# A change to a kernel

A Trainium2 kernel in raw Bass. Each change is traced through the code before it is run; then its result is given, and at the end why.

## The inputs

From the reference program:

~~~python
D_MODEL = 1024
BATCH = 1
SEQ = 256
DEPTH = 1
RET_WIDTH = D_MODEL
RET_HEADS = 8
RET_HEAD_DIM = RET_WIDTH // RET_HEADS
RET_CHUNK = 128
ROPE_BASE = 10000.0
LRU_WIDTH = D_MODEL
LRU_BLOCKS = 8
LRU_BLOCK_DIM = LRU_WIDTH // LRU_BLOCKS
LRU_C = 8.0
CONV_WIDTH = 4
MIX_WIDTH = RET_WIDTH + LRU_WIDTH
IN_SPLITS = (RET_WIDTH, 2 * RET_WIDTH, 3 * RET_WIDTH, 4 * RET_WIDTH, 4 * RET_WIDTH + LRU_WIDTH)
IN_WIDTH = 4 * RET_WIDTH + 2 * LRU_WIDTH
NORM_EPS = 1e-6
DEPTH_2 = 2
CTX_LEN = 256
GRID_W = 64
N_BRANCH = 3
BRANCH_W = D_MODEL // 2
HEAD_DIM = 64
ML_HEADS = 4
ML_HEAD_DIM = BRANCH_W // ML_HEADS
ML_CHUNK = 64
GQA_HEADS = BRANCH_W // HEAD_DIM
GQA_KV_HEADS = 2
GQA_GROUP = GQA_HEADS // GQA_KV_HEADS
NA_HEADS = BRANCH_W // HEAD_DIM
NA_WIN_R = 8
NA_WIN_C = 16
Q_BLOCK = 128
ROPE_THETA = 10000.0
FFN_DIM = ((8 * D_MODEL // 3 + 127) // 128) * 128
CONV_K = 3
EPS = 1e-6
IN_SPLITS_2 = tuple(sum(IN_SIZES[:i + 1]) for i in range(len(IN_SIZES) - 1))
def setup_inputs(seed=0):
    out = dict(first_inputs(seed))
    for name, value in second_inputs(seed + 1).items():
        if name != "x":
            out[name + "_2"] = value
    return out
def setup_inputs(seed=0):
    import zlib
    import numpy as np
    out = dict(_drawn_inputs(seed))
    spreads = {}
    factors = {'conv_b': 2.829,
     'gate_a_b': 34.225,
     'gate_x_b': 23.445,
     'g_post_ffn_2': 2.762,
     'g_ml_out_2': 3.097,
     'g_q_2': 8.0,
     'g_k_2': 8.0,
     'na_rpb_2': 25.557,
     'conv_b_2': 5.458}
    for name, (base, spread) in spreads.items():
        noise = np.random.default_rng([zlib.crc32(name.encode()), seed]).standard_normal(out[name].shape)
        drawn = base * np.exp(spread * noise) if base else spread * noise
        out[name] = jnp.asarray(drawn.astype(out[name].dtype))
    for name, factor in factors.items():
        out[name] = (out[name] * factor).astype(out[name].dtype)
    return out
~~~

## The kernel

This version passes the check below. Parts that the changes do not touch are left out, as marked.

~~~python
from contextlib import ExitStack
import numpy as np
import concourse.bass as bass
from concourse import mybir
F32 = mybir.dt.float32
F32R = mybir.dt.float32r
ACT = mybir.ActivationFunctionType
ALU = mybir.AluOpType
AX = mybir.AxisListType
P = 128
D = 1024
KD = D // P
# ... lines 13 to 15 left out
COLS = 512
# ... lines 17 to 20 left out
MOD_CHUNKS = 6 * D // COLS
# ... lines 22 to 98 left out
def build(nc, wst, x_in, ctx_in, vec_in, tab_in, rot_in, decay_in, gatew_in, rowg_in, gout_in, bias_in, out, plan,
# ... lines 100 to 105 left out
    resid = [sb("resid_c", [P, NT, D], 0), sb("resid_x", [P, NT, D], 8 * KB)]
    hT_hi = sb("hT_hi", [P, KD, TT], 16 * KB, F32R)
    hT_lo = sb("hT_lo", [P, KD, TT], 32 * KB, F32R)
    w_raw = sb("w_raw", [P, RING, KP * COLS], 48 * KB)
    w_hi = sb("w_hi", [P, RING, KP, COLS], 64 * KB, F32R)
    w_lo = sb("w_lo", [P, RING, KP, COLS], 80 * KB, F32R)
# ... lines 112 to 124 left out
    v1 = sb("v1", [P, NT, D], R + 48 * KB)
    sg = sb("sg", [P, NT, D], R + 56 * KB)
# ... lines 127 to 131 left out
    xn1 = sb("xn1", [P, NT, D], R + 32 * KB)
    xt_tmp = sb("xt_tmp", [P, KD, T], R + 48 * KB)
    onrm = sb("onrm", [P, 2, T], 40 * KB)
    gout_row = sb("gout_row", [P, D], R + 64 * KB)
    S = R
    xn = sb("xn", [P, 2 * NT, D], S)
    o_mix = sb("o_mix", [P, 2 * NT, D], S)
# ... lines 139 to 161 left out
    o_ffn = sb("o_ffn", [P, 2 * NT, D], 16 * KB)
# ... lines 163 to 173 left out
    mrow = small("mrow", [P, 2, COLS])
# ... lines 175 to 189 left out
    gain_mix = sb("gain_mix", [P, 2, D], R + 56.0625 * KB)
    gain_ffn = sb("gain_ffn", [P, 2, D], rows_at)
    junk_mix = sb("junk_mix", [P, 4, COLS], R + 48.0625 * KB)
    junk_ffn = sb("junk_ffn", [P, 4, COLS], 32 * KB)
# ... lines 194 to 199 left out
    bank = [es.enter_context(nc.psum_tensor(f"bank{b}", [P, 512], F32)) for b in range(8)]
# ... lines 201 to 215 left out
        def next(self, key):
            self.n += 1
            plan[(self.name, key)] = (self.name, self.n)
            return self.sem, 1
# ... lines 220 to 267 left out
    post_ms = Counter("post_ms")
# ... lines 269 to 288 left out
    stat_ready = Counter("stat_ready")
# ... lines 290 to 298 left out
    def take(pe, key, pool="rot"):
# ... lines 300 to 311 left out
    def psum(key):
        return bank[plan.get(("bank", key), (0, 1))[0]]
    def filled_at(key):
        kind, b, n, _ = plan.get(("filled", key), ("bank", 0, 1, 0))
        return bank_filled[b] if kind == "bank" else piece_used, n
# ... lines 317 to 320 left out
        last = l == LAYERS - 1
# ... lines 322 to 332 left out
    class Steps:
# ... lines 334 to 336 left out
        def next(self):
            return self.tell(self.chain, self.chain.n)
        def tell(self, counter, key):
            inc = counter.next(key)
            self.at = counter.name, counter.n
            return inc
        def drain(self, key):
            b, n = plan.get(("bank", key), (0, 1))
            self.at = f"bank_drained{b}", n
            return bank_drained[b], 1
        def last(self):
            return by_name[self.at[0]], self.at[1]
        def mark(self, counter, key):
            plan[(counter.name, key)] = self.at
    A, W = Steps("act_chain"), Steps("dve_chain")
    with nc.Block() as block:
# ... lines 353 to 382 left out
        def _(pe):
# ... lines 384 to 433 left out
            def gemm_tok(key, tts, x_hi, x_lo, tiles=KD, cols=COLS, at=0, **more):
# ... lines 435 to 778 left out
        def _(act):
# ... lines 780 to 791 left out
            def mod_rows(l, c):
                ahead(("mod", l, c))
                act.wait_ge(*filled_at(("mod", l, c)))
                if c >= 2:
                    act.wait_ge(*filled_at(("modT", l, c - 2)))
                a.activation(mrow[0:4, c % 2, :], psum(("mod", l, c))[0:4, :], ACT.Copy).then_inc(*A.drain(("mod", l, c)))
# ... lines 798 to 804 left out
            a.activation(rs[:, 0:2], ss[:, 0:2], ACT.Sqrt, scale=1.0 / D, bias=eps[:]).then_inc(*A.tell(root_ready, "b1"))
# ... lines 806 to 815 left out
            for g in range(KD // 2):
                ahead(("xT", g))
                act.wait_ge(*filled_at(("xT", g)))
                ps = psum(("xT", g))
                for j in range(2):
                    k = 2 * g + j
                    a.activation(xt_tmp[:, k, :], ps[:, j * T:(j + 1) * T], ACT.Copy, scale=V("norm_in_g", k))\
                        .then_inc(*(A.drain(("xT", g)) if j else A.next()))
# ... lines 824 to 826 left out
            for c in range(12):
                for g in range(2):
                    key = (("in", c), g)
                    if c < 2:
                        ahead(key)
                        act.wait_ge(*filled_at(key))
                        b = 4 * c + 2 * g
                        a.activation(xlT[:, b:b + 2, 3:T + 3], psum(key)[:].rearrange("p (b t) -> p b t", b=2), ACT.Copy)\
                            .then_inc(*A.drain(key))
                    elif c < 4:
                        ahead(key)
                        act.wait_ge(*filled_at(key))
                        b = 4 * (c - 2) + 2 * g
                        a.activation(glT[:, b:b + 2, :], psum(key)[:].rearrange("p (b t) -> p b t", b=2), ACT.Silu)\
                            .then_inc(*A.drain(key))
                    elif c >= 8:
                        ahead(key)
                        act.wait_ge(*filled_at(key))
                        dst = v1 if c < 10 else sg
                        a.activation(dst[:, g, (c % 2) * COLS:(c % 2 + 1) * COLS], psum(key)[:],
                                     ACT.Copy if c < 10 else ACT.Silu).then_inc(*A.drain(key))
# ... lines 848 to 866 left out
                if 4 <= c < 8:
                    for n in (2 * (c - 4), 2 * (c - 4) + 1):
                        key = ("gate", n)
                        ahead(key)
                        act.wait_ge(*filled_at(key))
                        a.activation(lru_r[:, n, :], psum(key)[:, 0:T], ACT.Sigmoid, bias=V("gate_a_b", n))\
                            .then_inc(*A.next())
                        a.activation(lru_i[:, n, :], psum(key)[:, T:2 * T], ACT.Sigmoid, bias=V("gate_x_b", n))\
                            .then_inc(*A.drain(key))
            for h in range(HEADS + 2):
                if h == HEADS:
                    ahead(("ry", HEADS - 1))
                    act.wait_ge(*filled_at(("ry", HEADS - 1)))
# ... lines 880 to 886 left out
                if h >= 1:
                    ahead(("ry", h - 1))
                    act.wait_ge(*filled_at(("ry", h - 1)))
# ... lines 890 to 896 left out
            for t in range(NT):
                a.activation(v1[:, t, :], resid[0][:, t, :], ACT.Square, accum_out=ss[:, 56 + t:57 + t]).then_inc(*A.next())
                act.wait_ge(*A.last())
                a.activation(rs[:, 56 + t:57 + t], ss[:, 56 + t:57 + t], ACT.Sqrt, scale=1.0 / D, bias=eps[:])\
                    .then_inc(*A.tell(root_ready, (0, "mix", t)))
            for t in range(NT):
# ... lines 903 to 906 left out
                a.activation(rs[:, t:t + 1], ss[:, t:t + 1], ACT.Sqrt, scale=1.0 / D, bias=eps[:])\
                    .then_inc(*A.tell(root_ready, ("b1out", t)))
            def norm_root(l, which, t):
# ... lines 910 to 912 left out
                a.activation(rs[:, 56 + t:57 + t], ss[:, 56 + t:57 + t], ACT.Sqrt, scale=1.0 / D, bias=eps[:])\
# ... lines 914 to 920 left out
            def output(l, which, w, tts, o, junk, gains, nxt):
                for c in range(2):
                    for g, t in enumerate(tts):
                        key = ((w, l, c), g)
                        ahead(key)
                        act.wait_ge(*filled_at(key))
                        if c == 0:
                            if which == "mix" and g == 0:
                                act.wait_ge(*merged_ready.at((l, KD - 1)))
                            a.activation(o[:, t, 0:COLS], psum(key)[:], ACT.Copy).then_inc(*A.next())
                        act.wait_ge(*A.last())
                        a.activation(junk[:, t, :], psum(key)[:], ACT.Square, accum_out=ss[:, 8 + 2 * t + c:9 + 2 * t + c])\
                            .then_inc(*(A.tell(stat_ready, (l, which, t)) if c else A.drain(key)))
                        if c:
                            act.wait_ge(*post_ms.at((l, which, t)))
                            a.activation(rs[:, 4 + t:5 + t], ss[:, 24 + t:25 + t], ACT.Sqrt, scale=1.0 / D, bias=eps[:])\
# ... lines 937 to 942 left out
                    if c == 0:
                        if which == "ffn":
                            act.wait_ge(*fT_ready.at((l, FB // 2 - 1)))
                        for s in sorted({t // 2 for t in tts}):
                            for half in range(2):
                                key = ("spread", l, which, s, half)
                                ahead(key)
                                act.wait_ge(*filled_at(key))
                                a.activation(gains[:, s, half * COLS:(half + 1) * COLS], psum(key)[:], ACT.Copy)\
                                    .then_inc(*A.drain(key))
                        A.mark(gain_ready, (l, which))
            for l in range(LAYERS):
# ... lines 955 to 964 left out
                def slots(keys, evacuate, tiles=KD, beside=None):
                    for p in range(tiles // KP):
                        for g, key in enumerate(keys):
                            if p == tiles // KP - 1:
                                ahead(key)
                                act.wait_ge(*filled_at(key))
# ... lines 971 to 973 left out
                def evac_T(key, dst, func=ACT.Copy, scale=1.0, nt=None, beside=None):
                    nt = nt or nq
                    per = 512 // nt
                    def evacuate(g, key):
                        a.activation(dst[:, g * per:(g + 1) * per, TT - nt:TT],
                                     psum(key)[:].rearrange("p (b t) -> p b t", b=per), func, scale=scale)\
                            .then_inc(*A.drain(key))
                    slots([(key, g) for g in range(4 // per)], evacuate, beside=beside)
                def evac_tok(key, ts, out_of, func=ACT.Copy, beside=None):
                    def evacuate(g, key):
                        dst, src = out_of(ts[g], psum(key))
                        a.activation(dst, src, func).then_inc(*A.drain(key))
                    slots([(key, g) for g in range(len(ts))], evacuate, beside=beside)
                def attention(kind, q_, prob):
                    units = [(h, t) for h in range(AH) for t in q_tts]
                    n = len(units)
                    def exponential(u):
# ... lines 991 to 996 left out
                        if u >= 4:
                            act.wait_ge(*filled_at((kind, "t", l, *units[u - 4])))
                        act.wait_ge(*neg_max.at((kind, l, h, t)))
                        a.activation(prob[:, u % 4, 0:nk], psum((kind, "s", l, h, t))[:, 0:nk], ACT.Exp,
                                     bias=att[:, u % 4, 0:1], accum_out=att[:, u % 4, 1:2])\
                            .then_inc(*A.drain((kind, "s", l, h, t)))
                        A.mark(exp_done, (kind, l, h, t))
                    def turned(u):
                        h, t = units[u]
                        if u >= 2:
                            hh, tt_ = units[u - 2]
                            if hh % 2 == 1 and tt_ == q_tts[-1]:
                                act.wait_ge(*filled_at((kind, "o", l, hh // 2)))
# ... lines 1010 to 1013 left out
                        act.wait_ge(*filled_at((kind, "t", l, h, t)))
                        a.activation(probT[:, u % 2, 0:nk], psum((kind, "t", l, h, t))[:, 0:nk], ACT.Copy)\
                            .then_inc(*A.drain((kind, "t", l, h, t)))
                    def output(u):
                        h, t = units[u]
                        if h % 2 == 1 and t == q_tts[-1]:
                            key = (kind, "o", l, h // 2)
                            ahead(key)
                            act.wait_ge(*filled_at(key))
                            a.activation(q_[:, h // 2, t0:TT], psum(key)[:, t0:TT], ACT.Copy).then_inc(*A.drain(key))
# ... lines 1024 to 1034 left out
                for g in range(2):
                    key = (("kv", l), g)
                    ahead(key)
                    act.wait_ge(*filled_at(key))
                    v_ = psum(key)[:].rearrange("p (t c) -> p t c", t=2)
                    a.activation(ak[:, 2 * g:2 * g + 2, :], v_[:, :, 0:P], ACT.Copy).then_inc(*A.tell(ak_raw, (l, g)))
                    a.activation(av[:, 2 * g:2 * g + 2, :], v_[:, :, P:T], ACT.Copy).then_inc(*A.drain(key))
                key = ("gates", l)
                ahead(key)
                act.wait_ge(*filled_at(key))
# ... lines 1045 to 1047 left out
                a.activation(rows[0:G, 1, :], psum(key)[64:64 + G, :], ACT.Identity, bias=V(f"f_bias{l}")[0:G])\
                    .then_inc(*A.drain(key))
# ... lines 1050 to 1057 left out
                for g, t in enumerate(q_tts):
                    key = (("aq", l), g)
                    ahead(key)
                    act.wait_ge(*filled_at(key))
                    a.activation(aq[:, t, :], psum(key)[:], ACT.Copy).then_inc(*A.drain(key))
# ... lines 1063 to 1067 left out
                for j in range(4):
                    key = ("gqT", l, j)
                    ahead(key)
                    act.wait_ge(*filled_at(key))
                    a.activation(gqT[:, j, t0:TT], psum(key)[:, t0:TT], ACT.Copy).then_inc(*A.drain(key))
                for j in range(2):
                    key = ("gkT", l, j)
                    ahead(key)
                    act.wait_ge(*filled_at(key))
                    a.activation(gkT[:, j, :], psum(key)[:], ACT.Copy).then_inc(*A.drain(key))
# ... lines 1078 to 1107 left out
                for h in range(MH):
                    key = ("my", l, h)
                    ahead(key)
                    act.wait_ge(*filled_at(key))
# ... lines 1112 to 1115 left out
                def merge(b, beside=None):
                    per = 512 // nq
                    for half in range(2):
                        def gate(g, key):
# ... lines 1120 to 1123 left out
                            a.activation(ptmp[:, g * per:(g + 1) * per, t0:TT],
                                         psum(key)[:].rearrange("p (b t) -> p b t", b=per), ACT.Sigmoid)\
                                .then_inc(*A.drain(key))
# ... lines 1127 to 1132 left out
                        if half == 1 and b < 2:
# ... lines 1134 to 1136 left out
                            act.wait_ge(*filled_at((("br", l, b, 1), 4 // per - 1)))
# ... lines 1138 to 1154 left out
                for c in range(FB // 2 + lag):
                    if c < FB // 2:
                        for g in range(4 // per):
                            key = (("up", l, c), g)
                            ahead(key)
                            act.wait_ge(*filled_at(key))
# ... lines 1161 to 1183 left out
        def _(dve):
# ... lines 1185 to 1210 left out
            def mod_cols(l, c):
                key = ("modT", l, c)
                dve.wait_ge(*filled_at(key))
                b = V(f"b_mod{l}", 4 * c, 4).unsqueeze(2).to_broadcast([P, 4, 2])
                v.tensor_tensor(modT[:, l, 4 * c:4 * c + 4, :], psum(key)[:, 0:8].rearrange("p (j s) -> p j s", s=2), b,
                                ALU.add).then_inc(*W.drain(key))
            def rotate(key, dst, b, rotated, tk):
                dve.wait_ge(*filled_at(key))
# ... lines 1219 to 1223 left out
                v.tensor_tensor(dst[:, b:b + 2, :], ps, rot[:, 0, :].unsqueeze(1).to_broadcast([P, 2, T]), ALU.mult)\
                    .then_inc(*W.drain(key))
# ... lines 1226 to 1273 left out
            def ret_decay(h):
                key = ("rs", h)
                dve.wait_ge(*filled_at(key))
                ps = psum(key)
                if h >= 2:
                    dve.wait_ge(*filled_at(("ro", h - 2)))
                v.tensor_tensor(sT[:, h % 2, 0:T], ps[:, 0:T], decay[:, h, :], ALU.mult).then_inc(*W.next())
                v.tensor_tensor(sT[:, h % 2, T:T + P], ps[:, T:T + P], decay[:, h, 0:P], ALU.mult).then_inc(*W.drain(key))
            def ret_stats(h):
                key = ("ro", h)
                dve.wait_ge(*filled_at(key))
# ... lines 1285 to 1291 left out
            def ret_norm(h):
# ... lines 1293 to 1300 left out
                if h >= 2:
                    dve.wait_ge(*filled_at(("ry", h - 2)))
                for t in range(NT):
                    v.tensor_scalar(onrm[:, h % 2, t * P:(t + 1) * P], ps[:, t * P:(t + 1) * P], mu[:, t:t + 1],
                                    bnst[:, 2 + h % 2, 2 + t:3 + t], ALU.subtract, ALU.mult)\
                        .then_inc(*(W.drain(key) if t == NT - 1 else W.next()))
                dve.wait_ge(*W.last())
                o = onrm[:, h % 2, :].rearrange("p (t c) -> p t c", t=NT)
                v.tensor_tensor(o, o, sg[:, :, h * P:(h + 1) * P], ALU.mult).then_inc(*W.tell(ret_y, h))
            def ret_lo(h):
                dve.wait_ge(*ret_hi.at(h))
                v.tensor_tensor(mix_lo[:, h, :], psum(("ry", h))[:, 0:T], mix_hi[:, h, :].bitcast(F32), ALU.subtract)\
                    .then_inc(*W.drain(("ry", h)))
            for c in (10, 11):
                for g in range(2):
                    dve.wait_ge(*drained_at((("in", c), g)))
            ret_decay(0)
            for h in range(HEADS):
                if h + 1 < HEADS:
                    ret_decay(h + 1)
                ret_norm(h)
                if h >= 1:
                    ret_lo(h - 1)
            ret_lo(HEADS - 1)
            for c in MODS_RET:
                mod_cols(0, c)
            for c in range(2):
                for t in range(NT):
                    key = (("out", c), t)
                    dve.wait_ge(*filled_at(key))
                    r = resid[1][:, t, c * COLS:(c + 1) * COLS]
                    v.tensor_tensor(r, psum(key)[:], r, ALU.add).then_inc(*W.drain(key))
                    if c == 0:
                        continue
                    W.mark(h1_ready, t)
                    if t == 0:
                        dve.wait_ge(gout_loaded, 16)
                    dve.wait_ge(*root_ready.at(("b1out", t)))
                    v.reciprocal(rs[:, 2 + t:3 + t], rs[:, t:t + 1]).then_inc(*W.next())
                    dve.wait_ge(*W.last())
                    v.scalar_tensor_tensor(resid[1][:, t, :], resid[1][:, t, :], rs[:, 2 + t:3 + t], gout_row[:],
                                           ALU.mult, ALU.mult).then_inc(*W.tell(resid_ready, (0, "mix", 2 + t)))
            def norm_gains(l, which):
                o = 0 if which == "mix" else 3
                pre = V(f"g_pre_{which}{l}", 0, KD)
                dve.wait_ge(*W.last())
                v.tensor_scalar(scol[:], modT[:, l, 8 * (o + 1):8 * (o + 2), :], 1.0, None, ALU.add).then_inc(*W.next())
                dve.wait_ge(*W.last())
                v.tensor_tensor(scol[:], scol[:], pre.unsqueeze(2).to_broadcast([P, KD, 2]), ALU.mult).then_inc(*W.next())
                g_post = V(f"g_post_{which}{l}", 0, KD)
                v.tensor_tensor(gcol[:], modT[:, l, 8 * (o + 2):8 * (o + 3), :], g_post.unsqueeze(2).to_broadcast([P, KD, 2]),
                                ALU.mult).then_inc(*W.tell(gcol_ready, (l, which)))
            def norm_tile(l, which, t):
                dve.wait_ge(*root_ready.at((l, which, t)))
                v.reciprocal(ss[:, 4 + t:5 + t], rs[:, 56 + t:57 + t]).then_inc(*W.next())
                dve.wait_ge(*W.last())
                v.tensor_scalar(xn[:, t, :], resid[t // 2][:, t % 2, :], ss[:, 4 + t:5 + t], None, ALU.mult)\
                    .then_inc(*W.tell(xn_ready, (l, which, t)))
            def norm(l, which, tts):
                o = 0 if which == "mix" else 3
                t0 = tts[0] * P
                for k in range(KD):
                    key = ("nT", l, which, k)
                    dve.wait_ge(*filled_at(key))
                    if k >= 4:
                        dve.wait_ge(*hT_hi_ready.at((l, which, k - 4)))
                    parts = [(1, T, TT)] if t0 else [(0, 0, T), (1, T, TT)]
                    for n, (s, u0, u1) in enumerate(parts):
                        v.tensor_scalar(ptmp[:, k % 4, u0:u1], psum(key)[:, u0:u1], scol[:, k, 1 - s:2 - s],
                                        modT[:, l, 8 * o + k, 1 - s:2 - s], ALU.mult, ALU.add)\
                            .then_inc(*(W.drain(key) if n == len(parts) - 1 else W.next()))
                    W.mark(hT_tmp_ready, (l, which, k))
                    if k:
                        norm_lo(l, which, k - 1, t0)
                norm_lo(l, which, KD - 1, t0)
            def norm_lo(l, which, k, t0):
                dve.wait_ge(*hT_hi_ready.at((l, which, k)))
                v.tensor_tensor(hT_lo[:, k, t0:TT], ptmp[:, k % 4, t0:TT], hT_hi[:, k, t0:TT].bitcast(F32), ALU.subtract)\
                    .then_inc(*W.tell(hT_ready, (l, which, k)))
            def post(l, which, w, tts, o, gains, nxt):
                dve.wait_ge(*gain_ready.at((l, which)))
                if nxt is not None:
                    norm_gains(*nxt)
                for g, t in enumerate(tts):
                    dve.wait_ge(*drained_at(((w, l, 0), g)))
                    v.tensor_tensor(o[:, t, 0:COLS], o[:, t, 0:COLS], gains[:, t // 2, 0:COLS], ALU.mult).then_inc(*W.next())
# ... lines 1387 to 1395 stand in the diff
                    r = resid[t // 2][:, t % 2, :]
                    v.scalar_tensor_tensor(r, o[:, t, :], ss[:, 28 + t:29 + t], r, ALU.mult, ALU.add)\
                        .then_inc(*W.tell(resid_ready, (*(nxt or ("end",)), t)))
                    if nxt is not None:
                        norm_tile(*nxt, t)
            for l in range(LAYERS):
                last = l == LAYERS - 1
                tts = list(range(4))
                q_tts = [2, 3] if last else tts
                t0 = q_tts[0] * P
                nq = TT - t0
                lag, conv_cols = ffn_lag(l)
                sets = [1] if last else [0, 1]
                G = GATE_ROWS
                if l == 0:
                    norm_gains(0, "mix")
                    for t in tts:
                        norm_tile(0, "mix", t)
                norm(l, "mix", tts)
                sq = gprob[:, 0, :]
                if last:
                    v.memset(ss[:, 8:24], 1.0).then_inc(*W.next())
                for g, t in enumerate(q_tts):
                    dve.wait_ge(*drained_at((("aq", l), g)))
                    dve.wait_ge(*W.last())
                    v.tensor_tensor(sq, aq[:, t, :], aq[:, t, :], ALU.mult).then_inc(*W.next())
                    dve.wait_ge(*W.last())
                    v.tensor_reduce(ss[:, 8 + 8 * t:16 + 8 * t], sq.rearrange("p (h d) -> p h d", h=AH), AX.X, ALU.add)\
                        .then_inc(*W.next())
                sq = gprob[:, 1, :]
                dve.wait_ge(*ak_raw.at((l, 1)))
                v.tensor_tensor(sq, ak[:].rearrange("p t c -> p (t c)"), ak[:].rearrange("p t c -> p (t c)"), ALU.mult)\
                    .then_inc(*W.next())
                dve.wait_ge(*W.last())
                v.tensor_reduce(ss[:, 40:48], sq.rearrange("p (h d) -> p h d", h=AH), AX.X, ALU.add).then_inc(*W.next())
                dve.wait_ge(*W.last())
                v.tensor_scalar(ss[:, 8:48], ss[:, 8:48], 1.0 / HD, EPS, ALU.mult, ALU.add).then_inc(*W.tell(qk_ss, l))
                dve.wait_ge(*qk_root.at(l))
                v.reciprocal(ss[:, 8:48], rs[:, 8:48]).then_inc(*W.next())
                dve.wait_ge(*W.last())
                v.tensor_scalar(ss[:, 8:40], ss[:, 8:40], float(HD) ** -0.5, None, ALU.mult).then_inc(*W.next())
                dve.wait_ge(*W.last())
                def heads(a_, n, ts, col, which):
                    t1 = ts[-1] + 1
                    heads_of = a_[:, ts[0]:t1, :].rearrange("p t (h d) -> p (t h) d", h=n)
                    m = n * len(ts)
                    v.tensor_tensor(heads_of, heads_of,
                                    ss[:, col + n * ts[0]:col + n * t1].unsqueeze(2).to_broadcast([P, m, HD]), ALU.mult)\
                        .then_inc(*W.next())
                    dve.wait_ge(*W.last())
                    v.tensor_tensor(heads_of, heads_of, rowg[:, l, which, :].unsqueeze(1).to_broadcast([P, m, HD]), ALU.mult)\
                        .then_inc(*W.next())
                    dve.wait_ge(*W.last())
                    for t in (2, 3):
                        s_ = tab[:, TAT["rope_sin"] + (t - 2) * HD:TAT["rope_sin"] + (t - 1) * HD]
                        q5 = a_[:, t, :].rearrange("p (h a b i) -> p h a b i", h=n, a=2, b=2)
                        t5 = gprob[:, t - 2, 0:n * HD].rearrange("p (h a b i) -> p h a b i", h=n, a=2, b=2)
                        s5 = s_.rearrange("p (a b i) -> p a b i", a=2, b=2)
                        for b in range(2):
                            v.tensor_tensor(t5[:, :, :, b, :], q5[:, :, :, 1 - b, :],
                                            s5[:, :, b, :].unsqueeze(1).to_broadcast([P, n, 2, 16]), ALU.mult)\
                                .then_inc(*W.next())
                    dve.wait_ge(*W.last())
                    image = a_[:, 2:4, :].rearrange("p t (h d) -> p t h d", h=n)
                    cos = tab[:, TAT["rope_cos"]:TAT["rope_cos"] + 2 * HD].rearrange("p (t d) -> p t d", t=2)
                    v.tensor_tensor(image, image, cos.unsqueeze(2).to_broadcast([P, 2, n, HD]), ALU.mult).then_inc(*W.next())
                    dve.wait_ge(*W.last())
                    v.tensor_tensor(a_[:, 2:4, :], a_[:, 2:4, :], gprob[:, 0:2, 0:n * HD], ALU.add).then_inc(*W.next())
                    dve.wait_ge(*W.last())
                def load_bias(h):
                    s = h % 4
                    dve.wait_ge(bias_loaded[s], 16 * (2 * l + h // 4 + 1))
                    b_ = nbias[:, s, :, :]
                    v.tensor_tensor(b_, b_, tab[:, TAT["window"]:TAT["window"] + GRID].unsqueeze(1).to_broadcast([P, 6, GRID]),
                                    ALU.add).then_inc(*W.next())
                def attention(kind, prob):
                    units = [(h, t) for h in range(AH) for t in q_tts]
                    n_ = len(units)
                    if kind == "na":
                        for h in range(AH // 2):
                            load_bias(h)
                        dve.wait_ge(*W.last())
                    def maxes(u):
# ... lines 1479 to 1482 left out
                        dve.wait_ge(*filled_at(key))
# ... lines 1484 to 1511 left out
                for t in q_tts:
                    W.mark(aq_ready, (l, t))
# ... lines 1514 to 1518 left out
                for t in tts:
                    W.mark(ak_ready, (l, t))
# ... lines 1521 to 1567 left out
                dve.wait_ge(*filled_at(key))
                v.tensor_copy(acol[:].rearrange("p t j g -> p (t j g)"), psum(key)[:, 0:8 * G]).then_inc(*W.drain(key))
                W.mark(acol_ready, l)
# ... lines 1571 to 1573 left out
                def ml_exponents(h, d, s):
                    mask = tab[:, TAT["causal"]:TAT["causal"] + P] if d == 0 else tab[:, TAT["anticausal"]:TAT["anticausal"] + P]
                    key = ("mb", l, h, d)
                    dve.wait_ge(*filled_at(key))
                    if h:
                        dve.wait_ge(*filled_at(("mh", l, h - 1, d, len(q_tts) // 2 - 1)))
# ... lines 1580 to 1587 left out
                    for n, (u0, u1, masked) in enumerate(ops):
# ... lines 1589 to 1592 left out
                        ins.then_inc(*(W.drain(key) if fin and s == 3 else W.next()))
                    W.mark(ml_e, (l, h, d, s))
                def ml_weights(h):
                    for s in range(4):
                        key = ("ms", l, h, s)
                        dve.wait_ge(*filled_at(key))
                        parts = [(d, u0, u1) for d in range(2) for u0, u1 in ml_ranges(d, s, t0 // P)]
                        for n, (d, u0, u1) in enumerate(parts):
                            dve.wait_ge(*ml_exp.at((l, h, d, s)))
                            w_ = ml_w[:, d, s, u0:u1]
                            v.tensor_tensor(w_, psum(key)[:, u0:u1], w_, ALU.mult)\
                                .then_inc(*(W.drain(key) if n == len(parts) - 1 else W.next()))
                    W.mark(ml_w_ready, (l, h))
                def ml_norm(h, d):
                    for g in range(len(q_tts) // 2):
                        key = ("mh", l, h, d, g)
                        dve.wait_ge(*filled_at(key))
# ... lines 1610 to 1621 left out
                        for j in range(2):
                            dst = ptmp[:, ta + j, h * P:(h + 1) * P]
                            if d == 0:
                                v.tensor_scalar(dst, ps[:, j, 0:P], rs[:, 50 + j:51 + j], None, ALU.mult)\
                                    .then_inc(*(W.drain(key) if j == 1 else W.next()))
                            else:
                                v.scalar_tensor_tensor(dst, ps[:, j, 0:P], rs[:, 50 + j:51 + j], dst, ALU.mult, ALU.add)\
                                    .then_inc(*(W.drain(key) if j == 1 else W.next()))
# ... lines 1630 to 1661 left out
                W.mark(ml_y, l)
                for h in range(MH):
                    key = ("my", l, h)
                    dve.wait_ge(*yT_hi_ready.at((l, 0, h)))
                    v.scalar_tensor_tensor(yT_lo[:, h, t0:TT], psum(key)[:, t0:TT], V(f"g_ml{l}", h),
                                           yT_hi[:, h, t0:TT].bitcast(F32), ALU.mult, ALU.subtract).then_inc(*W.drain(key))
                W.mark(yT_ready, (l, 0))
                def merge(b, beside=None):
                    per = 512 // nq
                    banks = 4 // per
                    for half in range(2):
# ... lines 1673 to 1681 left out
                        if b == 2:
                            W.mark(merged_sum, (l, half))
                    if b < 2:
# ... lines 1685 to 1690 left out
                        W.mark(yT_ready, (l, b + 1))
                def branch(b, half, g, per):
                    key = (("br", l, b, half), g)
                    dve.wait_ge(*filled_at(key))
# ... lines 1695 to 1698 left out
                    if b == 0:
                        v.tensor_tensor(m, ps, gate, ALU.mult).then_inc(*W.drain(key))
                        W.mark(gate_used, (l, b, half, g))
                    else:
                        v.tensor_tensor(gate, ps, gate, ALU.mult).then_inc(*W.drain(key))
# ... lines 1704 to 1719 left out
                for c in range(FB // 2 + lag):
                    for g in range(4 // per if c < FB // 2 else 0):
                        key = (("up", l, c), g)
                        dve.wait_ge(*conv_mid.at((l, c, g)))
                        for tap in (0, 2):
                            if tap == 2:
                                dve.wait_ge(*W.last())
                            for j in range(per):
# ... lines 1728 to 1732 left out
                                v.scalar_tensor_tensor(dst, src, V(f"ffn_w{l}", tap * 2 * FB + blk), dst, ALU.mult, ALU.add)\
                                    .then_inc(*(W.drain(key) if tap == 2 and j == per - 1 else W.next()))
                            W.mark(conv_done, (l, c))
# ... lines 1736 to 1751 left out
def pieces_of(w, cols):
# ... lines 1753 to 1755 left out
    return block.reshape(-1, KP, P, COLS).transpose(0, 2, 1, 3).reshape(-1, P, KP * COLS)
def chunk_columns(name, c):
    r = np.arange
    if name == "w_in":
        first = [8, 9, 10, 11, 0, 1, 2, 3, 4, 5, 6, 7][c]
        return r(first * COLS, (first + 1) * COLS)
    if name == "w_in_2":
# ... lines 1763 to 1772 left out
        if c < 9:
            first = [None, aq, mq, mk, mv, mo, nq, nq + BW, nq + 2 * BW][c]
            return r(first, first + COLS)
        return r(zg + (c - 9) * COLS, zg + (c - 8) * COLS)
# ... lines 1777 to 1779 left out
    return r(c * COLS, (c + 1) * COLS)
# ... lines 1781 to 1855 left out
def kernel(**inputs):
# ... lines 1857 to 1862 left out
    arrays = {
        "weights": weight_stream(x),
        "x": f(x["x"].reshape(NT, P, D).transpose(1, 0, 2)),
        "ctx": f(x["ctx_2"].reshape(NT, P, D).transpose(1, 0, 2)),
# ... lines 1867 to 1872 left out
        "norm_out_rows": f(np.broadcast_to(x["norm_out_g"][None], (P, D))),
        "window_bias": f(window_bias(x["na_rpb_2"])),
    }
    def emit(plan, planning):
# ... lines 1877 to 1880 left out
        out = nc.dram_tensor("out_0", (P, NT, D), F32, kind="ExternalOutput").ap()
# ... lines 1882 to 1890 left out
    return np.ascontiguousarray(got.transpose(1, 0, 2)).reshape(1, T, D)
~~~

## The check

Each version is built for the chip and then run in the instruction-level simulator with its race detector on. The run must end, and the outputs must be finite and agree with the reference within bounds. A version can fail by a data race, a semaphore race, a deadlock, NaN or inf, wrong values, a read of memory that it has not written, or a refusal by the build. The simulator fills memory that was never written with NaN and refuses most reads of bytes that still belong to an earlier tile. The race detector takes semaphore waits and drains, with what follows from them, as order. Queue order serves between TensorE's matmuls and transposes, except in the row-tile case below; on another engine it does not order a compute instruction's write after an earlier compute instruction's read, whatever the distance. It also counts as data races, when nothing orders them, two engines on one PSUM bank and 32-partition quadrant, reads included; two matmuls from different row tiles of one tiling mode into one bank and quadrant; and two Pool instructions in which different Q7 cores both read or both write the same 16 partitions, the cores being counted from each operand's start partition. A wait on an engine's compute instruction covers its earlier compute instructions. Most reads of SBUF or PSUM bytes last written under another tensor's name are refused, padding included.

## Change 1, to the kernel above

~~~diff
--- before.py
+++ after.py
@@ -1387,9 +1387,10 @@
                 for g, t in enumerate(tts):
                     key = ((w, l, 1), g)
                     dve.wait_ge(*stat_ready.at((l, which, t)))
-                    v.tensor_tensor(o[:, t, COLS:D], psum(key)[:], gains[:, t // 2, COLS:D], ALU.mult).then_inc(*W.drain(key))
                     v.tensor_tensor(ss[:, 24 + t:25 + t], ss[:, 8 + 2 * t:9 + 2 * t], ss[:, 9 + 2 * t:10 + 2 * t], ALU.add)\
                         .then_inc(*W.tell(post_ms, (l, which, t)))
+                    v.tensor_tensor(o[:, t, COLS:D], psum(key)[:], gains[:, t // 2, COLS:D], ALU.mult).then_inc(*W.drain(key))
+                    dve.wait_ge(*W.last())
                     dve.wait_ge(*post_root.at((l, which, t)))
                     v.reciprocal(ss[:, 28 + t:29 + t], rs[:, 4 + t:5 + t]).then_inc(*W.next())
                     dve.wait_ge(*W.last())
~~~

### Trace

1. The diff has one hunk, in `post` on the Vector queue. It swaps two instructions: the add into `ss[:, 24+t]` (increments `post_ms`) now precedes the multiply `o[:, t, COLS:D] = psum(key) * gains` (increments `bank_drained[b]`). It adds `dve.wait_ge(*W.last())` after the multiply. No shape, index, buffer or tag changes. Touched: `ss` columns 8..15 and 24..31, `rs[:, 4+t]`, `o`, `gains`, the bank of `((w, l, 1), g)`.

2. Columns by hand. t=0: the add reads `ss` 8, 9 and writes 24; the reciprocal reads `rs` 4 and writes `ss` 28. t=2: 12, 13 into 26, reciprocal into 30. t=3: 14, 15 into 27, `rs` 7, `ss` 31. Both operands keep their engine and memory; the multiply has one PSUM input.

3. Are the inputs of the moved add ordered? ACT writes `ss[:, 9+2t]` with the Square of c=1, which carries `A.tell(stat_ready, (l, which, t))`. `dve.wait_ge(*stat_ready.at(...))` still stands first in the trip. The Square of c=0 that writes `ss[:, 8+2t]` is an earlier ACT instruction, covered by that wait. Closed.

4. Is the write to `ss[:, 24+t]` ordered after earlier Vector reads of that column? The mix phase reads `ss[:, 8:48]` on Vector (the `heads` broadcasts), each followed by `dve.wait_ge(*W.last())`. The old order had no wait between multiply and add, so the add stands behind exactly the waits it had. ACT's earlier Sqrt read of column 24+t is covered by `stat_ready`, a later ACT instruction.

5. The PSUM bank, ACT against Vector. For c=1 ACT runs: Square reading `psum(key)`, then `act.wait_ge(*post_ms.at((l, which, t)))`, then the Sqrt. In the old order `post_ms` came after the multiply, so ACT's later work was ordered behind Vector's read of bank g. Now ACT may run on while the multiply reads the bank. Does ACT touch that bank? The Sqrt reads `ss[:, 24+t]` and writes `rs[:, 4+t]`, both SBUF. The Square of trip g+1 reads `psum(((w, l, 1), g+1))` after `filled_at` of that key. If g+1 had the same bank, PE would refill it only after the drain, which the multiply itself carries through `W.drain(key)`; if it is another bank there is no conflict. The body of `take` is left out. The printed drain remains attached to the reading instruction, so the refill protocol is unchanged. The Trainium skill, PSUM — Partial Sum Buffer, states that reads of one bank and quadrant by two engines collide; ACT's own read of bank g ends before `stat_ready`, which precedes the multiply.

6. What else did `post_ms` cover for ACT? The multiply's read of `gains[:, t//2, COLS:D]` and its write of `o[:, t, COLS:D]`. ACT within this `output` writes `gains` and `o[:, t, 0:COLS]` only under `c == 0`, earlier. Its Square of trip g+1 writes `junk[:, t+1, :]`: `junk_mix` spans R+48.0625 KB to R+56.0625 KB, where `gain_mix` begins, and `o_mix` is 16 KB from R. `junk_ffn` begins at 32 KB, `o_ffn` spans 16 to 32 KB. No overlap. ACT lines 937 to 942 are left out.

7. ACT and others after the loop. `o_mix` and `xn` both start at S. `norm_tile(*nxt, t)` writes `xn[:, t, :]` on Vector; its two waits are unchanged and the multiply still precedes it. Later phases hang on `resid_ready`, `xn_ready` or PSUM fills derived from them; these are Vector increments issued after the multiply, and a wait on them covers it. The last trip's multiply is therefore covered by `resid_ready` of t=3 as before.

8. The read of `o[:, t, :]` by `scalar_tensor_tensor`. Before, the multiply was covered through `post_ms`, `post_root` and through the `W.last()` after the reciprocal. Now the new wait names the multiply directly: `drain` sets `self.at = f"bank_drained{b}", n`, and `last` returns that semaphore and count. The wait after the reciprocal covers it a second time.

9. Is the new wait on `bank_drained[b] >= n` sound? `n` comes from `plan[("bank", key)]`, the count that this drain reaches. Could another increment meet it? Drain n-1 of the bank, possibly from ACT: PE's fill n follows it, `filled_at` orders ACT's Square, `stat_ready` orders the multiply. Drain n+1 needs fill n+1, which needs this drain. The increments form one chain, and only the multiply brings the count to n. `ret_norm` waits on a drain in the same manner, which shows `by_name` holds these names.

10. Deadlock? The new wait needs only the multiply, whose prerequisite `stat_ready` has passed. `post_ms` is now raised earlier; its count per trip is one, in the same order. ACT's Sqrt raises `post_root` without needing the multiply. No cycle forms.

11. Values: the two swapped instructions share no bytes, so results are unchanged.

12. No fault was found. The riskiest new access is the multiply's PSUM read and `gains` read running beside ACT's Sqrt; it is closed by `W.drain(key)` on the multiply and by the disjoint SBUF ranges. The forecast is a pass.

Verdict before the run: it passes the check (chance of passing: 91 in 100).

### Result

The version passed the check.

## Why change 1 passed

A near version failed with a data race:

~~~text
PsumBankConflict: PSUM bank conflict (core 0): Activation READ(bank3) and the earlier DVE READ(bank3) both use PSUM bank 3, partitions 0-31, and nothing orders them: the earlier instruction is DVE instruction #825 and engine Activation is only synchronized with DVE instructions through #817.
Prior Instruction I-16528 : DVE TensorTensor wait:S[bank_filled3]>=11 out=[dt.float32@o_mix_79_set+512:[[4096, 128], [1, 512]]] in=[dt.float32@bank3_set:[[512, 128], [1, 512]], dt.float32@gain_mix_124_set+512:[[2048, 128], [1, 512]]] op=AluOpType.mult  update:S[dve_chain]++1
[cut]
~~~

From that version to this one:

~~~diff
--- before.py
+++ after.py
@@ -1387,11 +1387,9 @@
                 for g, t in enumerate(tts):
                     key = ((w, l, 1), g)
-                    dve.wait_ge(*filled_at(key))
-                    v.tensor_tensor(o[:, t, COLS:D], psum(key)[:], gains[:, t // 2, COLS:D], ALU.mult).then_inc(*W.next())
                     dve.wait_ge(*stat_ready.at((l, which, t)))
-                    dve.wait_ge(*W.last())
                     v.tensor_tensor(ss[:, 24 + t:25 + t], ss[:, 8 + 2 * t:9 + 2 * t], ss[:, 9 + 2 * t:10 + 2 * t], ALU.add)\
-                        .then_inc(*W.drain(key))
-                    W.mark(post_ms, (l, which, t))
+                        .then_inc(*W.tell(post_ms, (l, which, t)))
+                    v.tensor_tensor(o[:, t, COLS:D], psum(key)[:], gains[:, t // 2, COLS:D], ALU.mult).then_inc(*W.drain(key))
+                    dve.wait_ge(*W.last())
                     dve.wait_ge(*post_root.at((l, which, t)))
                     v.reciprocal(ss[:, 28 + t:29 + t], rs[:, 4 + t:5 + t]).then_inc(*W.next())
~~~

The place most open to a fault is the Vector multiply's read of `psum(key)` for `key = ((w, l, 1), g)`. ACT reads the same bank in its Square at c=1, which carries `A.tell(stat_ready, (l, which, t))`. The check counts two engines on one bank and quadrant as a race, reads included; the Trainium skill, PSUM — Partial Sum Buffer, states that such reads collide on the chip as well. The line that keeps it right is `dve.wait_ge(*stat_ready.at((l, which, t)))`, first in the trip: the swap leaves the multiply behind it.

The near version put the multiply ahead of that wait, behind `dve.wait_ge(*filled_at(key))` only. The message prints that instruction: it waits on `bank_filled3`>=11, writes `o_mix` at +512, reads `bank3` and `gain_mix` at +512, and increments `dve_chain`. The Activation read is cut from the message; among the printed lines only the Square reads that fill on ACT, and it waits on `filled_at(key)` and ACT's own `A.last()`, not on the multiply. Both engines follow the fill and neither follows the other.

On the other side, `post_ms` no longer covers the multiply. ACT's Sqrt touches only `ss`, `rs` and its bias `eps`, and `W.drain(key)` stays on the multiply, so the bank is released only after that read. The added wait on `W.last()` names that drain. Chip behaviour: not run.

The trace in hindsight. Step 5 decided it: ACT's Square on bank g ends before `stat_ready`, and that wait still precedes the multiply, the order the near version lacked. Step 5 rested on the left-out body of `take` for the refill after the drain. Step 6 rested on ACT's left-out lines after the Sqrt. Step 7 took the waits of later phases on `resid_ready` and `xn_ready` without the printed waiting lines. Step 9 inferred the `by_name` entries from `ret_norm`. The pass settles these doubts for the simulator's detector only.

To carry over. When a Vector read of a PSUM bank is moved and ACT reads the same bank, check that one of the two reads stays behind a wait on the other rather than only on the fill, and that the drain increment stays on the bank's last reader or on a later compute instruction of that engine.
